# A change to a kernel

A Trainium2 kernel in raw Bass. Each change is traced through the code before it is run; then its result is given, and at the end why.

## The inputs

From the reference program:

~~~python
D_MODEL = 1024
BATCH = 1
SEQ = 512
DEPTH = 1
D_CONV = D_MODEL
CONV_WIDTH = 3
HEAD_DIM = 64
N_HEADS = D_MODEL // HEAD_DIM
N_KV_HEADS = N_HEADS // 8
GROUP = N_HEADS // N_KV_HEADS
WINDOW = 128
BLOCK = 128
N_BUCKETS = 32
MAX_DISTANCE = 128
D_FF = 4 * D_MODEL
EPS = 1e-6
NEG_INF = -1e30
Q_COLS = N_HEADS * HEAD_DIM
KV_COLS = N_KV_HEADS * HEAD_DIM
IN_COLS = 3 * D_CONV + Q_COLS + 2 * KV_COLS + 2 * D_MODEL
SPLITS = (D_CONV, 2 * D_CONV, 3 * D_CONV,
          3 * D_CONV + Q_COLS,
          3 * D_CONV + Q_COLS + KV_COLS,
          3 * D_CONV + Q_COLS + 2 * KV_COLS,
          3 * D_CONV + Q_COLS + 2 * KV_COLS + D_MODEL)
kernel_name = "hybrid_conv_swa_gated_block"
_drawn_inputs = setup_inputs
def setup_inputs(seed: int = 0) -> dict:
    key = jax.random.key(seed)
    ks = jax.random.split(key, 14)
    f32 = jnp.float32
    nrm = lambda k, shape, scale: jax.random.normal(k, shape, f32) * scale
    return {
        "x": nrm(ks[0], (BATCH, SEQ, D_MODEL), 1.0),
        "attn_norm_g": 1.0 + nrm(ks[1], (DEPTH, D_MODEL), 0.05),
        "w_in": nrm(ks[2], (DEPTH, D_MODEL, IN_COLS), D_MODEL ** -0.5),
        "conv_w": nrm(ks[3], (DEPTH, CONV_WIDTH, D_CONV), CONV_WIDTH ** -0.5),
        "w_conv_out": nrm(ks[4], (DEPTH, D_CONV, D_MODEL), D_CONV ** -0.5),
        "attn_sinks": nrm(ks[5], (DEPTH, N_HEADS), 0.5),
        "rel_bias": nrm(ks[6], (N_BUCKETS, N_HEADS), 0.5),
        "w_attn_out": nrm(ks[7], (DEPTH, Q_COLS, D_MODEL), Q_COLS ** -0.5),
        "w_o": nrm(ks[8], (DEPTH, D_MODEL, D_MODEL), D_MODEL ** -0.5),
        "mlp_norm_g": 1.0 + nrm(ks[9], (DEPTH, D_MODEL), 0.05),
        "w_up": nrm(ks[10], (DEPTH, D_MODEL, D_FF), D_MODEL ** -0.5),
        "w_down": nrm(ks[11], (DEPTH, D_FF, D_MODEL), D_FF ** -0.5),
        "final_norm_g": 1.0 + nrm(ks[12], (D_MODEL,), 0.05),
    }
def setup_inputs(seed=0):
    import zlib
    import numpy as np
    out = dict(_drawn_inputs(seed))
    spreads = {}
    factors = {'attn_sinks': 8.0}
    for name, (base, spread) in spreads.items():
        noise = np.random.default_rng([zlib.crc32(name.encode()), seed]).standard_normal(out[name].shape)
        drawn = base * np.exp(spread * noise) if base else spread * noise
        out[name] = __import__('jax').numpy.asarray(drawn.astype(out[name].dtype))
    for name, factor in factors.items():
        out[name] = (out[name] * factor).astype(out[name].dtype)
    return out
~~~

## The kernel

This version passes the check below. Parts that the changes do not touch are left out, as marked.

~~~python
from contextlib import ExitStack
import numpy as np
import concourse.bass as bass
from concourse import mybir
F32 = mybir.dt.float32
F32R = mybir.dt.float32r
ALU = mybir.AluOpType
ACT = mybir.ActivationFunctionType
P = 128
D = 1024
T = 512
KT = D // P
TB = T // P
HEADS, KV, HD = 16, 2, 64
# ... lines 15 to 27 left out
STAGES = 13
GC, GA, CO, AO, WO = range(5)
M1, N2, M6, M5, M7, M3, N4 = range(7)
# ... lines 31 to 59 left out
PARTED = [CO, AO] + list(range(WO, STAGES, 2))
def part_no(s, i):
    return 7 * PARTED.index(s) + i
def alone(s):
    return s in (WO, STAGES - 1)
# ... lines 65 to 71 stand in the diff
    return PART_SLOTS[n] if n < len(PART_SLOTS) else n % 3
def part_before(s, i):
    n, slots = part_no(s, i), [slot_of(p, k) for p in PARTED for k in range(7)]
    before = [m for m in range(n) if slots[m] == slots[n]]
    if not before:
        return GA, {3: M6, 4: M5, 0: M5, 1: M7, 2: M3}[slots[n]]
    return PARTED[before[-1] // 7], before[-1] % 7
# ... lines 79 to 115 left out
def build(nc, x, attn_norm_g, w_in, conv_w, w_conv_out, attn_sinks, rel_bias, w_attn_out, w_o,
          mlp_norm_g, w_up, w_down, final_norm_g, out):
    ctx = ExitStack()
    with ctx:
# ... lines 120 to 153 left out
        s_hi_tile = [place(f"s_hi_tile{i}", [P, 4, 2 * P], F32R, offset=o) for i, o in enumerate(slot_at)]
        s_lo_tile = [place(f"s_lo_tile{i}", [P, 4, 2 * P], F32R, offset=o + 2 * 4 * 4 * P) for i, o in enumerate(slot_at)]
# ... lines 156 to 199 left out
        eps = place("eps", [P, 1])
# ... lines 201 to 205 left out
        rms3 = place("rms3", [P, 3, TB])
# ... lines 207 to 213 left out
        bias_rows = nc.dram_tensor("bias_rows", (HEADS, 3 * P), F32)
        h_sums = nc.dram_tensor("h_sums", (4, 2, P, 8 * P), F32)
        pair = [ctx.enter_context(nc.psum_tensor(f"pair{i}", [P, 2, T], F32)) for i in range(4)]
        bank = [pair[i // 2][:, i % 2, :] for i in range(8)]
        def region(s, i):
            chain, n2 = ((0, 1), (3, 0), (1, 3), (0, 1))[s] if s < WO else (0, 1) if is_up(s) else (1, 3)
            return {N2: n2, M5: 2, M3: 2}.get(i, chain)
        B_SC, B_PT, B_PV, B_VT = 2, 4, 6, 7
        def sem(name):
            return ctx.enter_context(nc.semaphore(name))
        x_in = [sem(f"x_in{b}") for b in range(TB)]
        raw_in = [sem(f"raw_in{i}") for i in range(4)]
        rows_in, table_in, bias_out, bias_in, out_done = (
# ... lines 227 to 246 left out
        mix_t, mix_ready = sem("mix_t"), sem("mix_ready")
# ... lines 248 to 252 left out
        rrow_t, rrow_ready = sem("rrow_t"), sem("rrow_ready")
        b11_in, b22_in = sem("b11_in"), sem("b22_in")
        b12_in, b21_in = sem("b12_in"), sem("b21_in")
# ... lines 256 to 261 stand in the diff
        prod, drained, gfin_in = sem("prod"), sem("drained"), sem("gfin_in")
        passed = sem("passed")
        root_done, root3_part, root3_done = sem("root_done"), sem("root3_part"), sem("root3_done")
# ... lines 265 to 274 left out
        def f32(ap):
            return ap.bitcast(F32)
        def cols(start, size):
            return bass.ds(start, size)
        def wait_used(eng, s, i):
            eng.wait_ge(prod, 14 * s + 2 * i + 2)
# ... lines 281 to 312 left out
        def part_source(s, i):
            return {M1: a_part(s, 0, 0), N2: a_part(s, 0, 1), M6: sum_of(s, 2), M5: sum_of(s, 1),
                    M7: a_part(s, 1, 0), M3: a_part(s, 0, 1), N4: a_part(s, 1, 1)}[i]
# ... lines 316 to 321 left out
        def gate_part(i):
            if i == M6:
                return g_hi, g_lo
            if i in HS:
                slot = {M5: 0, M7: 1, M3: 2}[i]
# ... lines 327 to 329 left out
        def four(r):
            return pair[r][:, :, :].rearrange("p a (b n) -> p (a b) n", b=2)
# ... lines 332 to 338 left out
        def _(sp):
            def load_chunk(c, step, it, src):
# ... lines 341 to 347 left out
                sp.dma_start(dst, src).then_inc(raw_in[n], 16)
# ... lines 349 to 439 left out
        def _(pool):
            g = nc.gpsimd
            g.memset(ident[:, :], 0.0).then_inc(ident_step, 1)
            g.memset(eps[:, :], EPS).then_inc(ident_step, 1)
# ... lines 444 to 511 left out
        def _(pe):
# ... lines 513 to 646 left out
            def mixed_transposes(at_, r):
                i, j = CORNERS[at_]
                pe.wait_ge(mix_done, at_ + 1)
                pe.wait_ge(mix_ready, at_) if at_ in (1, 2) else None
# ... lines 651 to 667 left out
            def up_product(s, i, fresh, between=None):
                n, whi, wlo = weight_parts(s, i)
                acc = four(region(s, i))
                ahi, alo = h2_hi[i], h2_lo[i]
                for kind in range(3):
                    if kind == 0:
# ... lines 674 to 676 left out
                    elif kind == 1:
# ... lines 678 to 681 left out
                    w, a_ = ((whi, ahi), (whi, alo), (wlo, ahi))[kind]
                    for f in range(4):
                        for k in range(4):
                            last = mm(acc[:, f, :], w[:, k, f * P:(f + 1) * P], a_[:, k, :],
                                      start=(fresh and kind == 0 and k == 0 and f % 2 == 0),
                                      stop=(kind == 2 and k == 3), skip_group_check=True)
                        if kind == 2 and f % 2 == 1:
                            last.then_inc(prod, 1)
                    if between and kind == between[0]:
                        between[1]()
            def product(s, i, fresh, between={}):
                n, thi, tlo = weight_parts(s, i)
                if s < CO:
                    shi, slo = gate_part(i)
                else:
                    shi, slo = s_hi_tile[slot_of(s, i)], s_lo_tile[slot_of(s, i)]
                parts = [(shi, thi), (slo, thi), (shi, tlo)]
                order = [(b, kind) for b in range(2) for kind in range(3)] if by_blocks(s, i) else \
                    [(b, kind) for kind in range(3) for b in range(2)]
                if seeded(s) and i == N2:
                    order = [(0, 0), (0, 1), (1, 0), (1, 1), (0, 2), (1, 2)]
# ... lines 703 to 708 stand in the diff
                        if kind == 0:
                            pe.wait_ge(m_hi, n + 1)
                            if s >= CO:
                                pe.wait_ge(s_hi, part_no(s, i) + 1)
                            elif i in HS:
                                pe.wait_ge(hs_in[HS.index(i)], 32)
                        elif kind == 1:
                            if s >= CO:
                                pe.wait_ge(s_lo, part_no(s, i) + 1)
                        else:
                            pe.wait_ge(m_lo, n + 1)
                    a_, w = parts[kind]
                    for k in range(4):
                        last = mm(pair[region(s, i)][:, b, :], a_[:, k, b * P:(b + 1) * P], w[:, k, :],
                                  start=(fresh and kind == 0 and k == 0), stop=(kind == 2 and k == 3),
                                  skip_group_check=True)
                    if kind == 2:
                        last.then_inc(prod, 1)
                    if at_ in between:
                        between[at_]()
# ... lines 729 to 734 left out
                mixed_transposes(1, 3)
            def mixed_corner_12():
                mixed_transposes(2, 3)
# ... lines 738 to 747 stand in the diff
                    g = up_no(s)
                    if s == WO + 1:
                        pe.wait_ge(h2_raw, 8)
# ... lines 751 to 753 left out
                    pe.wait_ge(drained, drained_before(s + 1))
# ... lines 755 to 767 left out
                if s < WO:
# ... lines 769 to 774 left out
                    product(s, M1, True)
                    if s == GC:
                        pe.wait_ge(logits, QUADS * TB)
                    product(s, N2, s == GC, between={4: last_values_2} if s == GC else {})
                    pe.wait_ge(copied, copied_no(s, 1))
                    product(s, M6, False, between={2: last_values_3} if s == GC else {})
                    if s > GC:
                        pe.wait_ge(summed, summed_no(s - 1, 3))
                    product(s, M5, True)
# ... lines 784 to 786 left out
                    product(s, M7, False)
                    pe.wait_ge(copied, copied_no(s, 3))
                    product(s, M3, False)
                    pe.wait_ge(summed, summed_no(s, 2))
# ... lines 791 to 809 stand in the diff
                pe.wait_ge(drained, base_ + 2 + more)
                product(s, M7, False)
                pe.wait_ge(drained, base_ + 3 + more)
                product(s, M3, False)
                pe.wait_ge(drained, base_ + 4 + more)
# ... lines 815 to 817 left out
                product(s, N4, False, between={2: corner_12} if s == WO else {})
        @block.scalar
        def _(act):
# ... lines 821 to 826 left out
            def hi_chunks(s, step=0, it=0, chunks=(0, 1)):
                s1 = s + step * first_of(it)
                for e in chunks:
# ... lines 830 to 833 left out
                    a(wgt[weight_slot(s1)][:, 0, 1024 * e:1024 * e + 1024], raw[raw_slot(c1)][:, :],
                      ACT.Copy).then_inc(hi_ready, 1)
# ... lines 836 to 839 left out
            a(rms[:, 0, 0:1], eps[:, :], ACT.Sqrt)
            for b in range(TB):
# ... lines 842 to 845 left out
                a(rms[:, 0, b:b + 1], ssq[:, b:b + 1], ACT.Sqrt, bias=eps[:, :], scale=1.0 / D).then_inc(root_done, 1)
            def first_weights(at_):
                c = cols(512 * at_, 512)
                act.wait_ge(raw_in[raw_slot(0)], 16)
                a(wgt[weight_slot(S_KV)][:, 0, c], raw[raw_slot(0)][:, c], ACT.Copy).then_inc((first_hi, hi_ready)[at_], 1)
            first_weights(0)
            act.wait_ge(par_ready, 1)
            for k in range(KT):
# ... lines 854 to 858 left out
                a(h[:, 0, k, :], bank[k][:, :], ACT.Copy, scale=pcol[:, g1 + k:g1 + k + 1]).then_inc(h_hi, 1)
            hi_chunks(S_Q)
            act.wait_ge(half_ready[0], 1)
            a(ty[:, 1, :], bank[0][:, :], ACT.Copy).then_inc(free_act[0], 1)
# ... lines 863 to 867 left out
            def sum_high(k):
                act.wait_ge(hs_step, (3, 5, 7, 9)[k])
                a(hs_hi[k][:, :, :], hs_sum[k][:, :, :], ACT.Copy).then_inc(hs_split, 1)
            for m in range(4):
# ... lines 872 to 875 left out
                a(qa[:, 2 * m, :], bank[0][:, :], ACT.Copy).then_inc(free_act[0], 1)
            sum_high(3)
            def stage_queries(n):
# ... lines 879 to 881 left out
                for par in range(2):
                    half = slice(HD * par, HD * par + HD)
                    a(qs[half, :, par, ::-1], qa[half, :, cols(n * P, P)], ACT.Copy).then_inc(qs_hi, 1)
# ... lines 885 to 897 left out
            def probs_hi(n, qd):
                wait(act, pv_ready, 4 * n + qd)
                wait(act, t_ready, 4 * n + (qd + 1))
                a(pt[:, 0, 1, :], bank[B_PT][:, :], ACT.Copy).then_inc(pt_hi, 1)
            def lo_share(n, qd):
                wait(act, pv_ready, 4 * n + (qd + 1))
                a(pv_low[:, :], bank[B_PV][HD:2 * HD, :], ACT.Copy).then_inc(low_out, 1)
            def high_part(s, i):
                n, name = unit(s, i), MOVING[i]
                if name in ("T2", "T4"):
                    act.wait_ge(t_sum, 2 * s + ("T2", "T4").index(name) + 1)
                else:
                    act.wait_ge({"B11": b11_in, "B22": b22_in, "B21": b21_in, "T1": t1_in,
                                 "T3": t3_in}[name], 16 * (s + 1))
                if n == 0:
                    wait_strip(act, S_MIX + 9)
                elif n == 1:
                    act.wait_ge(lo_ready, 2 * S_OUT)
                else:
                    wait_used(act, *divmod(n - 2, 7))
                a(high[n % 2][:, :], home_raw[home_of(s, name)][:, :], ACT.Copy).then_inc(m_hi, 1)
            def mixer_block(n, it, before):
# ... lines 920 to 925 left out
                for j in range(2):
                    act.wait_ge(half_ready[j], at(lambda v: v + 1, 5, 3, it))
                    a(ta[:, j, :], bank[j][:, :], ACT.Copy).then_inc(free_act[j], 1)
                    if j == 0 and before is not None:
                        probs_hi(before, 3)
                hi_chunks(S_MIX + 2, 3, it)
                if before is not None:
                    lo_share(before, 3)
# ... lines 934 to 936 left out
                if before is None:
# ... lines 938 to 954 left out
            def gate(s, at_):
                i, j = CORNERS[at_]
                if at_ == 0 and s == GA:
                    wait_used(act, s, N2)
                    src = four(region(s, N2))
                elif at_ < 3:
                    act.wait_ge(summed, summed_no(s, at_ + 1))
                    src = (zc11, zc22, zc12)[at_]
                else:
                    wait_used(act, s, N4)
                    src = four(region(s, N4))
                if s == GC and at_ == 0:
                    act.wait_ge(logits, QUADS * TB)
                dst = four_of(mixed, i, j) if s == GC else attn_gate(at_)
                a(dst, src[:, :, :], ACT.Sigmoid).then_inc(gate_done, 1)
            def mixed_copy(at_):
                i, j = CORNERS[at_]
                act.wait_ge(mix_t, at_ + 1)
                a(four_of(mixed, i, j), four((3, 3, 3, 0)[at_])[:, :, :], ACT.Copy).then_inc(mix_ready, 1)
            def s_high(s, i):
                at_ = part_no(s, i)
                if i in (M1, N2, N4):
                    if s == CO:
                        for j in range(2):
                            act.wait_ge(free_dve[j], frees("D", j, S_OUT - 1))
                    elif s == AO:
                        act.wait_ge(pv_out, QUADS * TB)
                    elif s == WO:
                        act.wait_ge(mix_t, 4) if i == N2 else act.wait_ge(mix_ready, {M1: 2, N4: 1}[i])
                    else:
                        act.wait_ge(squared, 4 * ((s - 6) // 2) + {M1: 1, N4: 2, N2: 3}[i])
                else:
                    act.wait_ge(sums(s), sums_before(s) + {M7: 1, M6: 2, M5: 3, M3: 4}[i])
                wait_used(act, *part_before(s, i))
                src = four(0) if (s, i) == (WO, N2) else part_source(s, i)
                a(s_hi_tile[slot_of(s, i)][:, :, :], src[:, :, :], ACT.Copy).then_inc(s_hi, 1)
            def seed(s):
# ... lines 992 to 995 left out
                for b in range(2):
                    act.wait_ge(prod, 14 * s + 2 * M1 + b + 1)
                    a(pair[region(s, N2)][:, b, :], pair[region(s, M1)][:, b, :], ACT.Copy
                      ).then_inc((half_copied, copied)[b], 1)
            def copy_out(s, dst, i, scale=1.0):
                act.wait_ge(prod, 14 * s + 2 * i + 2)
# ... lines 1002 to 1007 left out
                elif s > WO and i in (M1, M6):
                    act.wait_ge(s_lo, part_no(s - 1, {M1: M6, M6: M5}[i]) + 1)
                a(dst[:, :, :], four(region(s, i))[:, :, :], ACT.Copy, scale=scale).then_inc(copied, 1)
# ... lines 1011 to 1033 left out
            s_high(CO, M1)
            high_part(GA, M7)
            s_high(CO, N2)
            high_part(GA, M3)
            copy_out(GA, zc22, M5)
            s_high(CO, M6)
            high_part(GA, N4)
            s_high(CO, M5)
            gate(GA, 1)
            high_part(CO, M1)
            s_high(CO, M7)
# ... lines 1045 to 1047 left out
            seed(CO)
            high_part(CO, M6)
            s_high(CO, M3)
# ... lines 1051 to 1061 stand in the diff
            high_part(AO, N2)
            seed(AO)
            high_part(AO, M6)
            s_high(AO, M5)
            high_part(AO, M5)
            s_high(AO, M7)
            copy_out(AO, zc12, M6, -1.0)
            high_part(AO, M7)
            s_high(AO, M3)
            s_high(AO, N4)
# ... lines 1072 to 1075 left out
            high_part(WO, M1)
            mixed_copy(1)
            s_high(WO, M1)
# ... lines 1079 to 1086 stand in the diff
                    a(dst[:, k, :], four(r)[:, k, :], ACT.Copy,
                      scale=pcol[:, g2 + 4 * j + k:g2 + 4 * j + k + 1]).then_inc(h2_raw, 1)
            def h2_high(i):
                src = {M1: h2_a11, N2: h2_a12, N4: h2_a22}.get(i, h2_sum[i])
# ... lines 1091 to 1096 left out
                a(h2_hi[i][:, :, :], src[:, :, :], ACT.Copy).then_inc(h2_split, 1)
            def square_part(n, b, ch, ready):
                act.wait_ge(drained, ready)
                wait(act, ss2_ready, n)
                a(ty[:, 0, :], res[:, b, 512 * ch:512 * ch + 512], ACT.Square,
                  accum_out=ss2[:, ch, b:b + 1]).then_inc(ss2_ready, 1)
            def square(s, at_):
                src, i, j = ((zc11, 0, 0), (zc22, 1, 1), (zc12, 0, 1), (zc11, 1, 0))[at_]
                act.wait_ge(relu_done, 4 * ((s - 5) // 2) + at_ + 1)
                if at_ == 0:
                    act.wait_ge(s_lo, part_no(s - 1, N4) + 1)
                a(a_part(s, i, j), src[:, :, :], ACT.Square).then_inc(squared, 1)
            def sum_squares(b, ch, part):
                a(tz[:, 0, 0:512], res[:, b, 512 * ch:512 * ch + 512], ACT.Square,
                  accum_out=ss3[:, part, b:b + 1]).then_inc(ss3_ready, 1)
            def early_squares(b):
# ... lines 1113 to 1134 stand in the diff
            h2_high(N2)
            for s in range(WO + 1, STAGES, 2):
# ... lines 1137 to 1152 stand in the diff
                    act.wait_ge(rr2_step, 1)
                    a(rr2[:, 0, :], ss2[:, 2, :], ACT.Sqrt, bias=eps[:, :], scale=1.0 / D).then_inc(rr2_step, 1)
                if first:
# ... lines 1156 to 1160 left out
                if first:
                    act.wait_ge(rrow_t, 1)
                    a(rrow[:, :], bank[7], ACT.Copy).then_inc(rrow_ready, 1)
# ... lines 1164 to 1166 left out
                s_high(s + 1, M1)
# ... lines 1168 to 1173 left out
                s_high(s + 1, N2)
# ... lines 1175 to 1177 left out
                s_high(s + 1, M6)
                high_part(s + 1, M5)
                s_high(s + 1, M5)
                high_part(s + 1, M7)
                s_high(s + 1, M7)
                high_part(s + 1, M3)
                s_high(s + 1, M3)
                if s + 2 >= STAGES:
                    act.wait_ge(s_lo, part_no(STAGES - 1, M5) + 1)
# ... lines 1187 to 1189 left out
                s_high(s + 1, N4)
                if s + 2 < STAGES:
# ... lines 1192 to 1195 left out
            a(rms3[:, 0, :], ss3[:, 0, :], ACT.Identity, bias=eps[:, :], scale=1.0 / D).then_inc(root3_part, 1)
            act.wait_ge(root3_part, 1)
            def root_of(b):
                act.wait_ge(drained, drained_before(STAGES - 1) + 6 + b)
# ... lines 1200 to 1204 left out
            def scale_early(b):
# ... lines 1206 to 1211 left out
                a(res[:, b, 512 * ch:512 * ch + 512], res[:, b, 512 * ch:512 * ch + 512], ACT.Copy,
                  scale=rms3[:, 2, b:b + 1]).then_inc(out_early[b], 1)
# ... lines 1214 to 1223 left out
        def _(dve):
            v = nc.vector
            def lo_chunks(s, step=0, it=0, chunks=(0, 1)):
                s1 = s + step * first_of(it)
                for e in chunks:
                    wait(dve, hi_ready, at(lambda w: 2 * w + e + 1, s, step, it))
                    w = wgt[weight_slot(s1)]
                    v.tensor_tensor(w[:, 1, 1024 * e:1024 * e + 1024], raw[raw_slot(2 * s1 + e)][:, :],
                                    f32(w[:, 0, 1024 * e:1024 * e + 1024]), ALU.subtract).then_inc(lo_ready, 1)
            for b in range(TB):
# ... lines 1234 to 1236 left out
                dst, src = (xn[:, b, :], xn[:, b, :]) if b < TB - 1 else (diag[:, :], ident[:, :])
                v.tensor_scalar(dst, src, rms[:, 1, b:b + 1], None, ALU.mult).then_inc(xn_ready, 1)
# ... lines 1239 to 1247 left out
            for k in range(KT):
# ... lines 1249 to 1253 left out
                v.scalar_tensor_tensor(out=h[:, 1, k, :], in0=bank[k][:, :], scalar=pcol[:, g1 + k:g1 + k + 1],
                                       in1=f32(h[:, 0, k, :]), op0=ALU.mult, op1=ALU.subtract).then_inc(h_ready, 1)
            lo_chunks(S_Q)
            for kg in range(KV):
                src = slice(HD * kg, HD * kg + HD)
# ... lines 1259 to 1268 left out
            def h_s3():
                v.tensor_tensor(hs_part[:, :, :], h_part(0, 0, 0), h_part(0, 1, 0), ALU.subtract).then_inc(hs_step, 1)
                v.tensor_tensor(hs_sum[0][:, :, :], h_part(1, 0, 0), h_part(1, 1, 0), ALU.subtract).then_inc(hs_step, 1)
                step_done(2)
                v.tensor_tensor(hs_sum[0][:, :, :], hs_part[:, :, :], hs_sum[0][:, :, :], ALU.add).then_inc(hs_step, 1)
            def h_s2():
                step_done(3)
                v.scalar_tensor_tensor(out=hs_sum[1][:, :, :], in0=h_part(0, 1, 1), scalar=-1.0, in1=hs_sum[0][:, :, :],
                                       op0=ALU.mult, op1=ALU.subtract).then_inc(hs_step, 1)
                step_done(4)
                v.tensor_tensor(hs_sum[1][:, :, :], hs_sum[1][:, :, :], h_part(1, 1, 1), ALU.subtract).then_inc(hs_step, 1)
            def h_s1():
                step_done(5)
                v.tensor_tensor(hs_sum[2][:, :, :], h_part(0, 0, 0), hs_sum[1][:, :, :], ALU.add).then_inc(hs_step, 1)
                step_done(6)
                v.tensor_tensor(hs_sum[2][:, :, :], hs_sum[2][:, :, :], h_part(1, 0, 0), ALU.add).then_inc(hs_step, 1)
            def h_s4():
                step_done(5)
                v.tensor_tensor(hs_sum[3][:, :, :], h_part(0, 0, 1), hs_sum[1][:, :, :], ALU.add).then_inc(hs_step, 1)
                step_done(8)
                v.tensor_tensor(hs_sum[3][:, :, :], hs_sum[3][:, :, :], h_part(1, 0, 1), ALU.add).then_inc(hs_step, 1)
# ... lines 1290 to 1314 left out
            def stage_queries(n):
                for par in range(2):
                    half, other = slice(HD * par, HD * par + HD), slice(HD - HD * par, 2 * HD - HD * par)
                    wait(dve, qs_hi, 2 * n + (par + 1))
                    v.tensor_tensor(qs[other, :, par, ::-1], qa[half, :, cols(n * P, P)], f32(qs[half, :, par, ::-1]),
                                    ALU.subtract).then_inc(qs_ready, 1)
# ... lines 1321 to 1343 left out
            def normalise(n, qd):
                s = qd % 2
                wait(dve, exp_ready, 4 * n + (qd + 1))
                v.tensor_tensor(tot[:, s, :], den[:, s, :], snk_d[:, s, :], ALU.add).then_inc(tot_ready, 1)
# ... lines 1348 to 1354 left out
            def probs_lo(n, qd):
                wait(dve, pt_hi, 4 * n + (qd + 1))
                v.tensor_tensor(pt[:, 1, 1, :], bank[B_PT][:, :], f32(pt[:, 0, 1, :]), ALU.subtract).then_inc(pt_ready, 1)
# ... lines 1358 to 1364 left out
            def conv(n, it, j):
# ... lines 1366 to 1372 left out
                for i in (1, 0):
                    dve.wait_ge(conv1, n * 6 + (3 * j + 2 - i))
                    v.scalar_tensor_tensor(out=ty[:, j, :], in0=tz[:, j, i:T + i], scalar=tap(i), in1=ty[:, j, :],
                                           op0=ALU.mult, op1=ALU.add).then_inc(conv1, 1)
# ... lines 1377 to 1381 left out
            def sum_t2(s):
                if s == WO:
                    dve.wait_ge(s_lo, part_no(AO, N4) + 1)
# ... lines 1385 to 1389 left out
                v.tensor_tensor(t2, b11, t3, ALU.add).then_inc(t_sum, 1)
            def sum_t4(s):
# ... lines 1392 to 1404 left out
                v.tensor_tensor(t4, b21, t2, ALU.add).then_inc(t_sum, 1)
            def low_part(s, i):
                n, home = unit(s, i), home_of(s, MOVING[i])
                dve.wait_ge(m_hi, n + 1)
                v.tensor_tensor(home_lo[home][:, :], home_raw[home][:, :], f32(high[n % 2][:, :]),
                                ALU.subtract).then_inc(m_lo, 1)
            def mixer_block(n, it, before):
# ... lines 1412 to 1417 left out
                if not first:
                    attention_out(before, 2)
                add_bias(n, 0)
                if not first:
                    probs_lo(before, 3)
                lo_chunks(S_MIX + 2, 3, it)
                if not first:
                    attention_out(before, 3)
# ... lines 1426 to 1449 left out
            v.tensor_tensor(vdif[:, :, :], vnat[:, 0:TB - 1, :], vnat[:, 1:TB, :], ALU.subtract).then_inc(v_ready, 1)
# ... lines 1451 to 1453 left out
            with dve.Fori(1, TB - 1) as n:
                mixer_block(n, Pass(n, 1, TB - 1), n - 1)
            mixer_block(TB - 1, TB - 1, TB - 2)
# ... lines 1457 to 1465 stand in the diff
                    for j in range(2):
                        dve.wait_ge(free_dve[j], frees("D", j, S_OUT - 1))
                elif s == AO:
                    dve.wait_ge(pv_out, QUADS * TB)
                elif s == WO:
                    dve.wait_ge(mix_ready, 3)
                else:
                    dve.wait_ge(squared, 4 * ((s - 4) // 2))
                v.tensor_tensor(a_part(s, 1, 0), a_part(s, 0, 0), a_part(s, 1, 0), ALU.subtract).then_inc(sums(s), 1)
            def s2(s):
# ... lines 1476 to 1480 left out
                v.scalar_tensor_tensor(out=sum_of(s, 2)[:, :, :], in0=a_part(s, 1, 1), scalar=-1.0, in1=a_part(s, 1, 0),
                                       op0=ALU.mult, op1=ALU.subtract).then_inc(sums(s), 1)
            def s1(s):
                dve.wait_ge(sums(s), sums_before(s) + 2)
                if s == AO:
                    wait_used(dve, GA, N4)
                v.tensor_tensor(sum_of(s, 1)[:, :, :], a_part(s, 0, 0), sum_of(s, 2)[:, :, :], ALU.add).then_inc(sums(s), 1)
# ... lines 1488 to 1500 stand in the diff
                v.tensor_tensor(r, r, pair[region(s, N4)][:, b, :], ALU.add).then_inc(drained, 1)
            def drain_last_m3(b):
                s = STAGES - 1
                dve.wait_ge(prod, 14 * s + 2 * M3 + b + 1)
                dve.wait_ge(drained, drained_before(s) + 5 + b)
                r = res[:, b, 512:D]
                v.tensor_tensor(r, r, pair[region(s, M3)][:, b, :], ALU.add).then_inc(drained, 1)
            def h2_low(i):
                src = {M1: h2_a11, N2: h2_a12, N4: h2_a22}.get(i, h2_sum[i])
                dve.wait_ge(h2_split, i + 1)
                v.tensor_tensor(h2_lo[i][:, :, :], src[:, :, :], f32(h2_hi[i][:, :, :]), ALU.subtract).then_inc(h2_ready, 1)
            def h2_s3_s2():
                dve.wait_ge(h2_raw, 16)
                v.tensor_tensor(h2_sum[M7][:, :, :], h2_a11[:, :, :], h2_a21[:, :, :], ALU.subtract).then_inc(h2_sums, 1)
                dve.wait_ge(h2_sums, 1)
                v.scalar_tensor_tensor(out=h2_sum[M6][:, :, :], in0=h2_a22[:, :, :], scalar=-1.0, in1=h2_sum[M7][:, :, :],
                                       op0=ALU.mult, op1=ALU.subtract).then_inc(h2_sums, 1)
            def h2_s1_s4():
                dve.wait_ge(h2_sums, 2)
                v.tensor_tensor(h2_sum[M5][:, :, :], h2_a11[:, :, :], h2_sum[M6][:, :, :], ALU.add).then_inc(h2_sums, 1)
                v.tensor_tensor(h2_sum[M3][:, :, :], h2_a12[:, :, :], h2_sum[M6][:, :, :], ALU.add).then_inc(h2_sums, 1)
            def token_sums():
                dve.wait_ge(ss2_ready, 2 * TB)
                v.tensor_tensor(ss2[:, 2, :], ss2[:, 0, :], ss2[:, 1, :], ALU.add).then_inc(rr2_step, 1)
# ... lines 1525 to 1530 left out
            def sum_c11(s):
                dve.wait_ge(copied, 3 * up_no(s) + 1)
                dve.wait_ge(prod, 14 * s + 2 * N2 + 2)
                v.tensor_tensor(zc11[:, :, :], zc11[:, :, :], four(region(s, N2)),
                                ALU.add).then_inc(summed, 1)
            def sum_c22(s):
                dve.wait_ge(copied, 3 * up_no(s) + 3)
                dve.wait_ge(prod, 14 * s + 2 * M7 + 2)
                v.tensor_tensor(zc22[:, :, :], zc22[:, :, :], four(region(s, M7)),
                                ALU.subtract).then_inc(summed, 1)
            def sum_c12(s):
                dve.wait_ge(prod, 14 * s + 2 * M3 + 2)
                v.tensor_tensor(zc12[:, :, :], zc12[:, :, :], four(region(s, M3)),
                                ALU.add).then_inc(summed, 1)
# ... lines 1545 to 1551 left out
            def gate_conv(at_):
                src = branch(CO, at_)
                dve.wait_ge(gate_done, at_ + 1)
                u = four_of(mixed, *CORNERS[at_])
                v.tensor_tensor(u, u, src[:, :, :], ALU.mult).then_inc(gated, 1)
            def gate_attn(at_):
                src = branch(AO, at_)
                dve.wait_ge(gate_done, 4 + at_ + 1)
                u = attn_gate(at_)
                v.tensor_tensor(u, u, src[:, :, :], ALU.mult).then_inc(weighed, 1)
            def merge(at_):
# ... lines 1563 to 1565 left out
                v.tensor_tensor(u, u, attn_gate(at_), ALU.add).then_inc(mix_done, 1)
            def relu(s, at_):
                z, src, i = ((zc11, zc11, 0), (zc22, zc22, 1), (zc12, zc12, 0), (zc11, four(region(s, N4)), 1))[at_]
                if at_ < 3:
                    dve.wait_ge(summed, summed_no(s, at_ + 1))
                else:
                    dve.wait_ge(prod, 14 * s + 2 * N4 + 2)
# ... lines 1573 to 1603 left out
            s_low(CO, M1)
            low_part(GA, M3)
            s_low(CO, N2)
# ... lines 1607 to 1611 left out
            s_low(CO, M6)
            low_part(CO, M1)
            s_low(CO, M5)
            sum_t4(CO)
            low_part(CO, N2)
            s_low(CO, M7)
            low_part(CO, M6)
            gate_conv(0)
            s1(AO)
# ... lines 1621 to 1634 stand in the diff
            sum_t4(AO)
            low_part(AO, N2)
            gate_conv(2)
            s_low(AO, M6)
# ... lines 1639 to 1641 left out
            s_low(AO, M5)
            low_part(AO, M5)
            merge(0)
            s_low(AO, M7)
            low_part(AO, M7)
            s_low(AO, M3)
            s_low(AO, N4)
# ... lines 1649 to 1656 left out
            merge(2)
            s_low(WO, M1)
            low_part(WO, M1)
# ... lines 1660 to 1690 stand in the diff
            sum_t4(WO + 1)
            drain_n4(WO, 1)
            h2_low(N2)
# ... lines 1694 to 1709 left out
            s_low(WO + 2, M1)
            sum_t2(WO + 2)
            low_part(WO + 1, M3)
            def factor(b):
                dve.wait_ge(root3_done, b + 1)
                v.reciprocal(rms3[:, 2, b:b + 1], rms3[:, 1, b:b + 1]).then_inc(fin_step, 1)
# ... lines 1716 to 1720 left out
            def scale_late(b):
# ... lines 1722 to 1724 left out
                v.scalar_tensor_tensor(out=r, in0=r, scalar=rms3[:, 2, b:b + 1], in1=gfin[:, 512 * ch:512 * ch + 512],
                                       op0=ALU.mult, op1=ALU.mult).then_inc(out_late, 1)
            for s in range(WO + 1, STAGES, 2):
                last = s + 2 > STAGES - 1
                if s > WO + 1:
                    drain(s - 1, 5, 1, 0, N4, ALU.add)
# ... lines 1731 to 1754 left out
                drain(s + 1, 0, 0, 0, M1, ALU.add)
# ... lines 1756 to 1758 left out
                if last:
                    drain(s + 1, 1, 0, 0, N2, ALU.add)
                more = 1 if last else 0
# ... lines 1762 to 1764 left out
                drain(s + 1, 1 + more, 0, 1, M6, ALU.subtract)
                s_low(s + 1, M7)
                low_part(s + 1, M7)
                drain(s + 1, 2 + more, 1, 1, M5, ALU.add)
                s_low(s + 1, M3)
                low_part(s + 1, M3)
                drain(s + 1, 3 + more, 1, 1, M7, ALU.subtract)
# ... lines 1772 to 1777 left out
                else:
                    sum_t2(s + 2)
                    drain(s + 1, 4 + more, 0, 1, M3, ALU.add)
# ... lines 1781 to 1785 left out
            drain_n4(STAGES - 1, 0)
# ... lines 1787 to 1790 left out
            drain_n4(STAGES - 1, 1)
# ... lines 1792 to 1794 left out
            v.tensor_scalar(res[:, 2, 512:D], res[:, 2, 512:D], rms3[:, 2, 2:3], None, ALU.mult).then_inc(out_early[2], 1)
# ... lines 1796 to 1814 left out
~~~

## The check

Each version is built for the chip and then run in the instruction-level simulator with its race detector on. The run must end, and the outputs must be finite and agree with the reference within bounds. A version can fail by a data race, a semaphore race, a deadlock, NaN or inf, wrong values, a read of memory that it has not written, or a refusal by the build. The simulator fills memory that was never written with NaN and refuses most reads of bytes that still belong to an earlier tile.

## Change 1, to the kernel above

~~~diff
--- before.py
+++ after.py
@@ -65,7 +65,7 @@
 def by_blocks(s, i):
     return i == N4 and alone(s) or s == STAGES - 1 and i == M3 or s == GC and i == M1
 def drained_before(s):
-    return 0 if s == WO else 8 + 6 * ((s - WO) // 2 - 1)
+    return 0 if s == WO else 7 + 6 * ((s - WO) // 2 - 1)
 PART_SLOTS = (3, 4, 0, 1, 2, 3, 4) + (0, 1, 2, 4, 0, 1, 2) + (4, 0, 1, 2, 0, 1, 2)
 def slot_of(s, i):
     n = part_no(s, i)
@@ -256,6 +256,7 @@
         m_hi, m_lo, t_sum = sem("m_hi"), sem("m_lo"), sem("t_sum")
         t1_base, t1_in, t3_base, t3_in = sem("t1_base"), sem("t1_in"), sem("t3_base"), sem("t3_in")
         copied, half_copied = sem("copied"), sem("half_copied")
+        o_seeded = sem("o_seeded")
         summed, relu_done = sem("summed"), sem("relu_done")
         squared, s_sum, s_hi, s_lo = sem("squared"), sem("s_sum"), sem("s_hi"), sem("s_lo")
         ao_sum = sem("ao_sum")
@@ -703,6 +704,8 @@
                 for at_, (b, kind) in enumerate(order):
                     if n == 0 and kind == 0:
                         pe.wait_ge(free_dve[b], frees("D", b, S_OUT - 1))
+                    if s == WO and i == N2 and kind == 0:
+                        pe.wait_ge(o_seeded, b + 1)
                     if seeded(s) and i == N2 and kind == 0:
                         pe.wait_ge(copied, copied_no(s, 1)) if b else pe.wait_ge(half_copied, s)
                     if b == 0:
@@ -738,10 +741,10 @@
             def mixed_corner_21():
                 mixed_transposes(3, 0)
             def corner_12():
-                pe.wait_ge(drained, 6)
+                pe.wait_ge(drained, 5)
                 residual_transposes(0, 1, 3)
             def corner_21():
-                pe.wait_ge(drained, 8)
+                pe.wait_ge(drained, 7)
                 residual_transposes(1, 0, 2)
             for s in range(STAGES):
                 if is_up(s):
@@ -791,19 +794,19 @@
                     product(s, N4, False, between={1: mixed_corner_22} if s == AO else {})
                     continue
                 base_ = drained_before(s)
-                more = 1 if alone(s) else 0
+                more = 1 if s == STAGES - 1 else 0
                 pe.wait_ge(weighed, 1) if s == WO else pe.wait_ge(summed, summed_no(s - 1, 1))
                 product(s, M1, True, between={2: mixed_corner_12, 3: mixed_corner_21} if s == WO else {})
                 if s == WO:
                     pe.wait_ge(mix_ready, 3)
                 if s == WO + 2:
                     pe.wait_ge(rrow_ready, 1)
-                product(s, N2, s < WO + 3)
-                pe.wait_ge(drained, base_ + 1)
+                product(s, N2, s == WO + 2)
+                pe.wait_ge(drained, base_ + 1) if s > WO else None
                 product(s, M6, False)
                 if s == WO:
                     pe.wait_ge(mix_ready, 4)
-                    pe.wait_ge(drained, 2)
+                    pe.wait_ge(drained, 1)
                     residual_transposes(0, 0, 0)
                 pe.wait_ge(summed, summed_no(s - 1, 3))
                 product(s, M5, True)
@@ -1051,11 +1054,11 @@
             high_part(CO, M5)
             copy_out(CO, zc12, M6, -1.0)
             s_high(CO, N4)
+            s_high(AO, M1)
             high_part(CO, M7)
-            s_high(AO, M1)
+            s_high(AO, N2)
             high_part(CO, M3)
             copy_out(CO, zc22, M5)
-            s_high(AO, N2)
             high_part(CO, N4)
             s_high(AO, M6)
             high_part(AO, M1)
@@ -1079,8 +1082,12 @@
             high_part(WO, N2)
             mixed_copy(2)
             s_high(WO, N2)
+            for b in range(2):
+                act.wait_ge(prod, 14 * WO + 2 * M1 + b + 1)
+                act.wait_ge(mix_ready, 3) if b == 0 else None
+                a(pair[region(WO, N2)][:, b, :], pair[region(WO, M1)][:, b, :], ACT.Copy).then_inc(o_seeded, 1)
+            high_part(WO, M6)
             mixed_copy(3)
-            a(rms3[:, 1, 0:1], eps[:, :], ACT.Sqrt)
             def raw_corner(at_, dst, j, r):
                 act.wait_ge(rt_ready, at_ + 1)
                 for k in range(4):
@@ -1113,22 +1120,22 @@
                 act.wait_ge(drained, drained_before(STAGES - 1) + (2 if b < 2 else 5))
                 wait(act, ss3_ready, b)
                 sum_squares(b, early(b), 0)
-            high_part(WO, M6)
             s_high(WO, M6)
+            a(rms3[:, 1, 0:1], eps[:, :], ACT.Sqrt)
             high_part(WO, M5)
             s_high(WO, M5)
             s_high(WO, M7)
             high_part(WO, M7)
             raw_corner(0, h2_a11, 0, 0)
             h2_high(M1)
-            square_part(0, 0, 0, 2)
-            square_part(1, 1, 0, 2)
+            square_part(0, 0, 0, 1)
+            square_part(1, 1, 0, 1)
             high_part(WO, M3)
             s_high(WO, M3)
             high_part(WO, N4)
             s_high(WO, N4)
-            square_part(2, 2, 1, 5)
-            square_part(3, 3, 1, 5)
+            square_part(2, 2, 1, 4)
+            square_part(3, 3, 1, 4)
             high_part(WO + 1, M1)
             raw_corner(1, h2_a22, 1, 0)
             raw_corner(2, h2_a12, 1, 3)
@@ -1137,16 +1144,16 @@
                 first = s == WO + 1
                 high_part(s, N2)
                 if first:
-                    square_part(4, 0, 1, 6)
-                    square_part(5, 1, 1, 6)
+                    square_part(4, 0, 1, 5)
+                    square_part(5, 1, 1, 5)
                     raw_corner(3, h2_a21, 0, 2)
                 high_part(s, M6)
                 if first:
                     h2_high(M6)
                 copy_out(s, zc11, M1)
                 if first:
-                    square_part(6, 2, 0, 7)
-                    square_part(7, 3, 0, 8)
+                    square_part(6, 2, 0, 6)
+                    square_part(7, 3, 0, 7)
                     h2_high(M5)
                 high_part(s, M5)
                 if first:
@@ -1457,9 +1464,8 @@
             def s_low(s, i):
                 slot = slot_of(s, i)
                 dve.wait_ge(s_hi, part_no(s, i) + 1)
-                if (s, i) == (WO, N2):
-                    dve.wait_ge(mix_ready, 4)
-                v.tensor_tensor(s_lo_tile[slot][:, :, :], part_source(s, i)[:, :, :], f32(s_hi_tile[slot][:, :, :]),
+                src = four(0) if (s, i) == (WO, N2) else part_source(s, i)
+                v.tensor_tensor(s_lo_tile[slot][:, :, :], src[:, :, :], f32(s_hi_tile[slot][:, :, :]),
                                 ALU.subtract).then_inc(s_lo, 1)
             def s3(s):
                 if s == CO:
@@ -1488,13 +1494,15 @@
             def s4(s):
                 dve.wait_ge(sums(s), sums_before(s) + 3)
                 dve.wait_ge(s_lo, part_no(s, N2) + 1)
+                if s == WO:
+                    dve.wait_ge(mix_ready, 4)
                 v.tensor_tensor(a_part(s, 0, 1), a_part(s, 0, 1), sum_of(s, 2)[:, :, :], ALU.add).then_inc(sums(s), 1)
             def drain(s, k, i, j, after, op):
                 dve.wait_ge(prod, 14 * s + 2 * after + 2)
                 wait(dve, drained, drained_before(s) + k)
                 v.tensor_tensor(corner(i, j), corner(i, j), pair[region(s, after)][:, :, :], op).then_inc(drained, 1)
             def drain_n4(s, b):
-                before = drained_before(s) + 6 + b + (1 if s == STAGES - 1 else 0)
+                before = drained_before(s) + (7 if s == STAGES - 1 else 5) + b
                 dve.wait_ge(prod, 14 * s + 2 * N4 + b + 1)
                 dve.wait_ge(drained, before)
                 r = res[:, 2 + b, 0:512]
@@ -1621,14 +1629,14 @@
             low_part(CO, M5)
             s_low(CO, M3)
             s_low(CO, N4)
+            s_low(AO, M1)
             low_part(CO, M7)
+            s_low(AO, N2)
             sum_t2(AO)
             low_part(CO, M3)
             sum_c22(CO)
-            s_low(AO, M1)
             low_part(CO, N4)
             gate_conv(1)
-            s_low(AO, N2)
             low_part(AO, M1)
             sum_c12(CO)
             gate_conv(3)
@@ -1660,31 +1668,30 @@
             gate_attn(3)
             merge(3)
             sum_t4(WO)
+            s_low(WO, N2)
             low_part(WO, N2)
-            s_low(WO, N2)
             s3(WO)
             s2(WO)
             dve.wait_ge(res_in[0], 16)
-            drain(WO, 0, 0, 0, M1, ALU.add)
             s_low(WO, M6)
             low_part(WO, M6)
             s1(WO)
-            drain(WO, 1, 0, 0, N2, ALU.add)
+            drain(WO, 0, 0, 0, N2, ALU.add)
             s4(WO)
             s_low(WO, M5)
             low_part(WO, M5)
             s_low(WO, M7)
-            drain(WO, 2, 0, 1, M6, ALU.subtract)
+            drain(WO, 1, 0, 1, M6, ALU.subtract)
             low_part(WO, M7)
             dve.wait_ge(res_in[1], 16)
-            drain(WO, 3, 1, 1, M5, ALU.add)
+            drain(WO, 2, 1, 1, M5, ALU.add)
             h2_low(M1)
             low_part(WO, M3)
             s_low(WO, M3)
-            drain(WO, 4, 1, 1, M7, ALU.subtract)
+            drain(WO, 3, 1, 1, M7, ALU.subtract)
             low_part(WO, N4)
             s_low(WO, N4)
-            drain(WO, 5, 0, 1, M3, ALU.add)
+            drain(WO, 4, 0, 1, M3, ALU.add)
             sum_t2(WO + 1)
             low_part(WO + 1, M1)
             drain_n4(WO, 0)
~~~

### Trace

1. The diff, in its order.
- `drained_before`: offset 8 becomes 7.
- New semaphore `o_seeded`.
- `product`: at (WO, N2), kind 0, PE waits for `o_seeded` b+1.
- `corner_12` and `corner_21`: thresholds 6, 8 become 5, 7.
- PE stage loop: `more` is 1 only at the last stage; in the changed call N2 is fresh only at WO+2; the wait before M6 is skipped at WO; residual transpose (0,0) waits for `drained` 1.
- ACT and DVE, AO: M1 and N2 splits move earlier.
- ACT, WO: two copies from `pair[region(WO, M1)]` to `pair[region(WO, N2)]`; `high_part(WO, M6)` moves up; the dummy Sqrt moves down.
- `square_part` thresholds fall by one.
- `s_low(WO, N2)` reads `four(0)`, and its `mix_ready` 4 wait moves to `s4(WO)`.
- DVE: the WO drain of M1 goes and later indices shift; `s_low(WO, N2)` precedes `low_part(WO, N2)`.

2. Do the drain counts still add up? At WO the drains are N2 k=0, M6 k=1, M5 k=2, M7 k=3, M3 k=4, then `drain_n4` with `before` 5 and 6: seven in all. `drained_before(WO + 2)` gives 7, and stage 8 gives 13. A middle down stage has M1, M6, M5, M7, M3, N4: six. The last has M1, N2, M6, M5, M7, then M3 at 5 and 6 and N4 at 7 and 8, which matches `7 if s == STAGES - 1`. The counts agree.

3. PE thresholds at WO, with base 0 and more 0. M7 waits for 2 (M6 drained), M3 for 3 (M5 drained, region 2), N4 for 4 (M7 drained). `corner_12` waits for 5 (M3 added to corner (0,1)), `corner_21` for 7 (both N4 halves). The squares at 1, 4, 5, 6, 7 follow the final drains of corners (0,0), (1,1), (0,1) and the two N4 blocks. No off-by-one appears.

4. Without the M1 drain, can M6 add onto M1 in region 1 before it is read? `region(WO, M1)` is 1 and `region(WO, N2)` is 3. ACT copies region 1 to region 3 and raises `o_seeded`. PE passes `o_seeded` 1 and 2 inside N2, before M6 in its program. The read of region 1 is complete by then, so the skipped wait is replaced.

5. Does the seed write collide in region 3? `mixed_copy(2)` reads `four(3)`, and `act.wait_ge(mix_ready, 3)` follows it. The corner-2 transposes ended before that copy. Seed b=0 writes bank 6 while PE may still write bank 3 (M1, b=1); these differ. N2 b=0 may write bank 6 while ACT writes bank 7, and b=1 waits for `o_seeded` 2. No collision.

6. Can the new waits close a cycle? ACT waits for `prod` of M1 after `s_high(WO, N2)`. PE's M1 needs `high_part(WO, M1)`, `s_high(WO, M1)` and their low parts, all earlier, and its nested transposes need `mix_done` 4 and `mix_ready` 2, from earlier DVE and ACT lines. `high_part(WO, M6)` waits for use of unit n−2, again M1. `mixed_copy(3)` then gives `mix_ready` 4, which PE needs only after M6. No cycle.

7. AO reorder: AO M1 has slot 0, last used by CO M6; AO N2 has slot 1, last used by CO M5. `s_high` waits for those products. High parts through CO M5 and the M6 copy-out precede on ACT; `low_part(CO, M5)` precedes on DVE. CO M7's high part precedes the wait on CO M5. `s_hi` and `s_lo` still count in part order: CO N4, AO M1, AO N2, AO M6. No deadlock in the printed lines.

8. Is the moved read in `s_low(WO, N2)` ordered? It waits for `s_hi`, which follows `mix_t` 4, so `four(0)` is written. PE overwrites it in `residual_transposes(0, 0, 0)` only after N2, which waited for that `s_lo`. The later in-place write in `s4(WO)` waits for `mix_ready` 4. On the read side, ACT's `mixed_copy(3)` also reads `four(0)`, and no semaphore orders it against DVE's read; the Trainium skill, on PSUM, counts two engines reading one bank × quadrant together as a collision. Between them ACT has two 512-column copies gated by `prod` and a high part, so overlap in time is unlikely but not excluded. This stays a possible fault.

9. What does N2 add onto? Its `fresh` is now `s == WO + 2`, false at WO, so every N2 matmul has `start` false. The Trainium skill, on PSUM, says ScalarE writes leave `has_written` alone, and a matmul without `first_mm` adds only where the bit is set and overwrites where it is clear. The seed therefore survives only in columns whose bit the last TensorE work on region 3 left set.

10. Which TensorE work was last there? For `seed(CO)`, region 3 was GA's chain, full 512-column products. For AO, region 1 was CO's chain, again full width. For WO, region 3 last received `mixed_transposes(0..2, 3)`: `mixed_corner_12` calls `mixed_transposes(2, 3)`, and `mixed_copy` reads all 1024 columns of `four(3)`. A corner of 512 × 256 needs eight 128 × 128 transposes, four per bank.

11. Do those transposes leave all bits set? An fp32 transpose sets its own columns' bits, but one with `first_mm` also clears the whole 2 KiB bank across the quadrants it writes. If each of four transposes in a bank starts its own group, only the last 128 columns end set; in the other 384 the seed is overwritten by N2. The body, lines 651 to 667, is left out, so the flags cannot be read. `up_product`, with `start` only for `f % 2 == 0`, shows that a second start in a bank matters in this code; a block transpose that accumulates nothing has no such need.

12. Consequence if the bits are clear: `drain(WO, 0, 0, 0, N2, ALU.add)` adds N2 without M1 in those columns, and no separate M1 drain remains. Corner (0,0) of the residual loses a whole product term: finite but wrong, on every schedule. Before the change N2 began with `start` true and M1 was drained separately, so the old version never depended on these bits.

13. Weighing: counts, slots, semaphores and ordering close. The unordered pair of reads of `four(0)` is only possible. The seed over block-transposed banks fails on every schedule if each transpose carries its own start, and passes if the hidden helper starts once per bank. No printed line re-sets the bits between the transposes and the seed. The forecast leans to wrong values, with considerable doubt because of the hidden flags.

Verdict before the run: it gives wrong values (chance of passing: 47 in 100).

### Result

The version failed with a data race.

~~~text
PsumBankConflict: PSUM bank conflict (core 0): Activation READ(pair0) and the earlier DVE READ(pair0) both use PSUM bank 0, partitions 0-31, and nothing orders them: the earlier instruction is DVE instruction #530 and engine Activation is only synchronized with DVE instructions through #528.
Prior Instruction I-6939 : DVE TensorTensor wait:S[s_hi]>=16 out=[dt.float32r@s_lo_tile0_78_set:[[1024, 128], [1, 1024]]] in=[dt.float32@pair0_set:[[1024, 128], [1, 1024]], dt.float32@s_hi_tile0_73_set:[[1024, 128], [1, 1024]]] op=AluOpType.subtract  update:S[s_lo]++1
Current Instruction I-5587 : ACT Activation wait:S[mix_t]>=4 out=[dt.float32@mixed_65_set+256:[[4096, 128], [512, 4], [1, 256]]] in=[dt.float32@pair0_set:[[1024, 128], [1, 1024]], 0, 1, 0] func=ActivationFunctionType.Copy  update:S[mix_ready]++1
~~~

## Trying a fix

Step 8 found this pair. DVE #530, `s_low(WO, N2)`, waits for `s_hi` 16 and reads `four(0)`; the Activation read is `mixed_copy(3)`, waiting only for `mix_t` 4. ACT must wait for that split's `s_lo` increment, number 16, before `mixed_copy(3)`.

~~~diff
--- before.py
+++ after.py
@@ -1088,4 +1088,5 @@
                 a(pair[region(WO, N2)][:, b, :], pair[region(WO, M1)][:, b, :], ACT.Copy).then_inc(o_seeded, 1)
             high_part(WO, M6)
+            act.wait_ge(s_lo, part_no(WO, N2) + 1)
             mixed_copy(3)
             def raw_corner(at_, dst, j, r):
~~~

The DVE read completes before ACT reads bank 0 or 1. `s_high(WO, N2)` precedes the wait on ACT, and the printed DVE lines before `s_low(WO, N2)` need no `mixed_copy(3)`, so no cycle shows. No count changes. The remaining risk is the one in steps 9 to 12: if the left-out transposes clear earlier bits in region 3, N2 overwrites the seed and the values come out wrong. Chance of passing: 68 in 100.

The patched version gave wrong values.

~~~text
output 0 (1, 512, 1024): relative error 1.584e-01 (under 2e-2 is asked for); farthest at (0, 294, 155): -0.09197241812944412 for 1.271384596824646
~~~

### A second try, on top of the first

The first fault is gone: no conflict is reported, and the values it hid now show. Relative error 1.584e-01 on output 0 fits steps 9 to 12. `product(s, N2, s == WO + 2)` gives no start at WO, so the `o_seeded` copy in region 3 counts only where written-bits are set. `mixed_transposes` used region 3 last; its left-out body likely starts each 128-column block, clearing 384 of 512 columns per bank, where N2 overwrites M1. The seed needs a region whose written-bits are set in all columns, such as one last filled by full-width products. Region 2 is one: AO's M5 starts over 512 columns per bank and M3 adds. Its readers precede `mix_t` 4, and the printed `pe.wait_ge(drained, 1)` already puts the N2 drain before WO's M5. Region 0 holds corner 3, region 1 M1.

~~~diff
--- before.py
+++ after.py
@@ -217,5 +217,5 @@
         bank = [pair[i // 2][:, i % 2, :] for i in range(8)]
         def region(s, i):
-            chain, n2 = ((0, 1), (3, 0), (1, 3), (0, 1))[s] if s < WO else (0, 1) if is_up(s) else (1, 3)
+            chain, n2 = ((0, 1), (3, 0), (1, 3), (0, 1))[s] if s < WO else (0, 1) if is_up(s) else (1, 2 if s == WO else 3)
             return {N2: n2, M5: 2, M3: 2}.get(i, chain)
         B_SC, B_PT, B_PV, B_VT = 2, 4, 6, 7
~~~

The seed, the N2 product and the drain all take their region from `region(WO, N2)`, so they move together to banks 4 and 5, whose bits AO left set; N2 then adds to M1. WO's M5 restarts region 2 after `drained` 1. Later stages keep region 3, fresh at WO + 2. The remaining risk is a left-out line that uses region 2 between AO and WO, or a second cause of wrong values. Chance of passing: 82 in 100.

The patched version passed the check.

The runs confirm both patches: the `s_lo` wait ended the conflict report, and moving N2 to region 2 then gave right values. No chip ran the patched version. The count of 384 cleared columns and the claim that all region 2 readers precede `mix_t` 4 rest on left-out lines, at which the try guessed. The wait puts `mixed_copy(3)` after DVE's split; the seed stays.

## Why change 1 failed

Two rules decide the case. The first stands in the message and on the Trainium skill's PSUM page: two engines may not use one bank and quadrant together, reads included. Before the change, `s_low(WO, N2)` waited for `mix_ready` 4 and read `part_source`, an SBUF copy, so DVE stayed off `four(0)`.

The second is the skill's rule on written-bits: a ScalarE write sets none, and a matmul without `first_mm` overwrites where the bit is clear. Before the change N2 started fresh and M1 was drained by DVE on its own, so the bits in region 3 did not matter. Region 2 was last filled in AO by `product(s, M5, True)`, whose start covers 512 columns per bank, and by M3 on top.

A chip would be harmed if the reads overlapped: the skill gives `PSUM_COLLISION`, status 1004 and wrong read data, measured for ScalarE with VectorE reads. That overlap on this kernel is not run.

The trace in hindsight. Step 8 found the exact pair and the absence of a semaphore, then set it aside because overlap was "unlikely but not excluded". Timing was assumed to matter, but the check fails any bank conflict that nothing orders. Step 13 repeated the error with "only possible", and its statement that semaphores and ordering close was false for this pair.

Steps 9 to 12 named a second fault, and the two tries' runs fit them: with the reads ordered, the values were wrong, and moving the seed and N2 from region 3 to region 2 was enough to right them. That cleared bits were the cause is inferred from this. The flags in the left-out helper are still unread, so how many columns lost the seed is not known, and no printed line traces the loss to the output place that the message names. The forecast of wrong values was right about a real fault that the conflict hid; the error was in ranking the certain failure below it.

The recounts in steps 2, 3 and 7 hold.

To carry over. When a change points one engine's read at a PSUM tile instead of an SBUF copy and drops its wait, list every other engine's access to those banks and quadrants, reads included, and require that semaphores order each pair, directly or through other waits, whatever the likely timing. When it seeds a PSUM region for a product without a start, find the last TensorE work there and ask which bits it left set.
